# Finer-grained hand-offs in layer norm and the attention output projection, with reordered start-up loads and look-ahead projection slots

A Trainium2 kernel in raw Bass, reviewed for correctness before it was run.

## The reference

~~~python
import math
import jax
import jax.numpy as jnp
from jax import lax
import numpy as np
D_MODEL = 1024
BATCH = 1
SEQ = 1024
DEPTH = 2
DEC_BATCH = 8
DEC_SEQ = 1
PAST_LEN = 256
PAGE_SIZE = 128
N_A_LAYERS = DEPTH // 2
N_B_LAYERS = DEPTH - N_A_LAYERS
EXPAND = 2
D_INNER = EXPAND * D_MODEL
HEADDIM_A = 64
N_HEADS_A = D_INNER // HEADDIM_A
D_STATE = 128
N_GROUPS_A = 8
HEADS_PER_GROUP = N_HEADS_A // N_GROUPS_A
CONV_W = 4
CONV_DIM = D_INNER + 2 * N_GROUPS_A * D_STATE
IN_PROJ_A = D_INNER + CONV_DIM + N_HEADS_A
SSD_CHUNK = 128
DT_MIN = 0.001
DT_MAX = 0.1
HEAD_DIM_B = 64
N_HEADS_B = D_MODEL // (2 * HEAD_DIM_B)
QK_WIDTH_B = N_HEADS_B * 2 * HEAD_DIM_B
V_WIDTH_B = N_HEADS_B * 2 * HEAD_DIM_B
Q_BLOCK = 128
ROPE_THETA = 10000.0
D_FF = 4 * D_MODEL
DN_ALPHA = (2 * DEPTH) ** 0.25
DN_BETA = (8 * DEPTH) ** -0.25
LN_EPS = 1e-5
RMS_EPS = 1e-5
kernel_name = 'yoco_mamba2_diffattn_step'
def layer_norm(x, g, b):
    xf = x.astype(jnp.float32)
    mu = jnp.mean(xf, -1, keepdims=True)
    var = jnp.mean(jnp.square(xf - mu), -1, keepdims=True)
    return ((xf - mu) * lax.rsqrt(var + LN_EPS) * g + b).astype(x.dtype)
def rms_norm(x, g):
    xf = x.astype(jnp.float32)
    return (xf * lax.rsqrt(jnp.mean(xf * xf, -1, keepdims=True) + RMS_EPS) * g).astype(x.dtype)
def lambda_init_fn(layer):
    return 0.8 - 0.6 * math.exp(-0.3 * layer)
def rope(x, pos):
    half = HEAD_DIM_B // 2
    inv = ROPE_THETA ** (-jnp.arange(half, dtype=jnp.float32) / half)
    ang = pos.astype(jnp.float32)[:, None] * inv[None, :]
    cos = jnp.cos(ang)[None, :, None, None, :]
    sin = jnp.sin(ang)[None, :, None, None, :]
    xf = x.astype(jnp.float32)
    x1, x2 = xf[..., :half], xf[..., half:]
    return jnp.concatenate([x1 * cos - x2 * sin, x2 * cos + x1 * sin], -1).astype(x.dtype)
def causal_conv(xbc, prefix, w, b):
    xpad = jnp.concatenate([prefix.astype(xbc.dtype), xbc], axis=1)
    y = lax.conv_general_dilated(xpad, w[:, None, :].astype(xbc.dtype), window_strides=(1,),
                                 padding='VALID', dimension_numbers=('NWC', 'WIO', 'NWC'),
                                 feature_group_count=CONV_DIM)
    return y + b, xpad[:, -(CONV_W - 1):]
def ssd_scan(x, dt, a, bmat, cmat, h0):
    f32 = jnp.float32
    bt, l = x.shape[:2]
    q = math.gcd(l, SSD_CHUNK)
    nc = l // q
    G, R, P, N = N_GROUPS_A, HEADS_PER_GROUP, HEADDIM_A, D_STATE
    xs = (x.astype(f32) * dt[..., None]).reshape(bt, nc, q, G, R, P)
    da = jnp.moveaxis((dt * a).reshape(bt, nc, q, G, R), 2, -1)
    cs = jnp.cumsum(da, axis=-1)
    bm = bmat.astype(f32).reshape(bt, nc, q, G, N)
    cm = cmat.astype(f32).reshape(bt, nc, q, G, N)
    idx = jnp.arange(q)
    causal = idx[:, None] >= idx[None, :]
    decay = jnp.exp(jnp.where(causal, cs[..., :, None] - cs[..., None, :], -jnp.inf))
    cb = jnp.einsum('bclgn,bcsgn->bcgls', cm, bm)
    y_diag = jnp.einsum('bcgls,bcgrls,bcsgrp->bclgrp', cb, decay, xs)
    decay_to_end = jnp.exp(cs[..., -1:] - cs)
    chunk_states = jnp.einsum('bcsgn,bcgrs,bcsgrp->bcgrpn', bm, decay_to_end, xs)
    chunk_decay = jnp.exp(cs[..., -1])
    def step(h, inp):
        st, dec = inp
        return h * dec[..., None, None] + st, h
    h_final, h_prev = lax.scan(step, h0.astype(f32).reshape(bt, G, R, P, N),
                               (jnp.moveaxis(chunk_states, 1, 0), jnp.moveaxis(chunk_decay, 1, 0)))
    h_prev = jnp.moveaxis(h_prev, 0, 1)
    y_off = jnp.einsum('bclgn,bcgrpn,bcgrl->bclgrp', cm, h_prev, jnp.exp(cs))
    y = (y_diag + y_off).reshape(bt, l, N_HEADS_A, P)
    return y, h_final.reshape(bt, N_HEADS_A, P, N)
def mamba2_mixer(x, conv_prefix, h0, w_in, conv_w, conv_b, dt_bias, a_log, d_skip, norm_g, w_out):
    f32 = jnp.float32
    bt, l, _ = x.shape
    gn = N_GROUPS_A * D_STATE
    zxbcdt = x @ w_in
    z = zxbcdt[..., :D_INNER]
    xbc = zxbcdt[..., D_INNER:D_INNER + CONV_DIM]
    dt_raw = zxbcdt[..., D_INNER + CONV_DIM:]
    xbc, conv_state = causal_conv(xbc, conv_prefix, conv_w, conv_b)
    xbc = jax.nn.silu(xbc)
    xh = xbc[..., :D_INNER].reshape(bt, l, N_HEADS_A, HEADDIM_A)
    bmat = xbc[..., D_INNER:D_INNER + gn].reshape(bt, l, N_GROUPS_A, D_STATE)
    cmat = xbc[..., D_INNER + gn:].reshape(bt, l, N_GROUPS_A, D_STATE)
    dt = jax.nn.softplus(dt_raw.astype(f32) + dt_bias.astype(f32))
    a = -jnp.exp(a_log.astype(f32))
    y, h_final = ssd_scan(xh, dt, a, bmat, cmat, h0)
    y = y + d_skip.astype(f32)[:, None] * xh.astype(f32)
    y = y.reshape(bt, l, D_INNER) * jax.nn.silu(z.astype(f32))
    yg = y.reshape(bt, l, N_GROUPS_A, D_INNER // N_GROUPS_A)
    yg = yg * lax.rsqrt(jnp.mean(yg * yg, -1, keepdims=True) + RMS_EPS)
    y = (yg.reshape(bt, l, D_INNER) * norm_g).astype(x.dtype)
    return y @ w_out, conv_state, h_final.astype(x.dtype)
def shared_kv(h, w_kv, pos):
    bt, l, _ = h.shape
    kv = h @ w_kv
    k = rope(kv[..., :QK_WIDTH_B].reshape(bt, l, N_HEADS_B, 2, HEAD_DIM_B), pos)
    v = kv[..., QK_WIDTH_B:].reshape(bt, l, N_HEADS_B, 2 * HEAD_DIM_B)
    return k, v
def diff_attn_prompt(q, k, v, lam):
    b, s = q.shape[:2]
    nblk = s // Q_BLOCK
    scale = HEAD_DIM_B ** -0.5
    qb = jnp.moveaxis(q.reshape(b, nblk, Q_BLOCK, N_HEADS_B, 2, HEAD_DIM_B), 1, 0)
    kpos = jnp.arange(s)
    def block(args):
        qi, i = args
        sc = jnp.einsum('bqhmd,bkhmd->bhmqk', qi, k).astype(jnp.float32) * scale
        qpos = i * Q_BLOCK + jnp.arange(Q_BLOCK)
        sc = jnp.where(kpos[None, :] <= qpos[:, None], sc, -jnp.inf)
        p = jax.nn.softmax(sc, axis=-1)
        w = (p[:, :, 0] - lam * p[:, :, 1]).astype(v.dtype)
        return jnp.einsum('bhqk,bkhe->bqhe', w, v)
    out = lax.map(block, (qb, jnp.arange(nblk)))
    return jnp.moveaxis(out, 0, 1).reshape(b, s, N_HEADS_B, 2 * HEAD_DIM_B)
def diff_attn_sample(q, k_new, v_new, k_past, v_past, lam):
    t = q.shape[1]
    lp = k_past.shape[1]
    scale = HEAD_DIM_B ** -0.5
    sc_past = jnp.einsum('bqhmd,bkhmd->bhmqk', q, k_past).astype(jnp.float32)
    sc_new = jnp.einsum('bqhmd,bkhmd->bhmqk', q, k_new).astype(jnp.float32)
    tri = jnp.arange(t)[:, None] >= jnp.arange(t)[None, :]
    sc_new = jnp.where(tri, sc_new, -jnp.inf)
    p = jax.nn.softmax(jnp.concatenate([sc_past, sc_new], -1) * scale, axis=-1)
    w = (p[:, :, 0] - lam * p[:, :, 1]).astype(v_new.dtype)
    return (jnp.einsum('bhqk,bkhe->bqhe', w[..., :lp], v_past)
            + jnp.einsum('bhqk,bkhe->bqhe', w[..., lp:], v_new))
def diff_attention(x, k, v, k_past, v_past, pos, lam_init, w_q, lq1, lk1, lq2, lk2, subln_g, w_o):
    f32 = jnp.float32
    bt, l, _ = x.shape
    q = rope((x @ w_q).reshape(bt, l, N_HEADS_B, 2, HEAD_DIM_B), pos)
    lam = (jnp.exp(jnp.sum(lq1.astype(f32) * lk1.astype(f32)))
           - jnp.exp(jnp.sum(lq2.astype(f32) * lk2.astype(f32))) + lam_init)
    if k_past is None:
        o = diff_attn_prompt(q, k, v, lam)
    else:
        o = diff_attn_sample(q, k, v, k_past, v_past, lam)
    o = rms_norm(o, subln_g) * (1.0 - lam_init)
    return o.reshape(bt, l, V_WIDTH_B) @ w_o
def sq_relu_mlp(x, w_up, w_down):
    return jnp.square(jax.nn.relu(x @ w_up)) @ w_down
def trunk(x, pos, conv_init, ssm_init, k_past, v_past, p):
    conv_out, ssm_out = [], []
    k_sh, v_sh = None, None
    for layer in range(DEPTH):
        if layer < N_A_LAYERS:
            i = layer
            y, cst, hst = mamba2_mixer(x, conv_init[i], ssm_init[i], p['w_in_a'][i], p['conv_w_a'][i],
                                       p['conv_b_a'][i], p['dt_bias_a'][i], p['a_log_a'][i],
                                       p['d_skip_a'][i], p['norm_a'][i], p['w_out_a'][i])
            conv_out.append(cst)
            ssm_out.append(hst)
        else:
            if layer == N_A_LAYERS:
                k_sh, v_sh = shared_kv(x, p['w_kv'], pos)
            j = layer - N_A_LAYERS
            y = diff_attention(x, k_sh, v_sh, k_past, v_past, pos, lambda_init_fn(layer),
                               p['w_q_b'][j], p['lambda_q1_b'][j], p['lambda_k1_b'][j],
                               p['lambda_q2_b'][j], p['lambda_k2_b'][j], p['subln_b'][j], p['w_o_b'][j])
        x = layer_norm(DN_ALPHA * x + y, p['ln_g'][layer, 0], p['ln_b'][layer, 0])
        x = layer_norm(DN_ALPHA * x + sq_relu_mlp(x, p['w_up'][layer], p['w_down'][layer]),
                       p['ln_g'][layer, 1], p['ln_b'][layer, 1])
    return x, jnp.stack(conv_out), jnp.stack(ssm_out), k_sh, v_sh
def setup_inputs(seed: int = 0) -> dict:
    key = jax.random.key(seed)
    ks = jax.random.split(key, 32)
    f32 = jnp.float32
    n_pages = PAST_LEN // PAGE_SIZE
    n_phys = (DEC_BATCH * n_pages * 5) // 4
    def nrm(k, shape, scale):
        return jax.random.normal(k, shape, f32) * scale
    x_prompt = nrm(ks[0], (BATCH, SEQ, D_MODEL), 1.0)
    x_sample = nrm(ks[1], (DEC_BATCH, DEC_SEQ, D_MODEL), 1.0)
    state_conv = nrm(ks[2], (N_A_LAYERS, DEC_BATCH, CONV_W - 1, CONV_DIM), 1.0)
    state_ssm = nrm(ks[3], (N_A_LAYERS, DEC_BATCH, N_HEADS_A, HEADDIM_A, D_STATE), 0.1)
    cache_k = nrm(ks[4], (n_phys, PAGE_SIZE, N_HEADS_B, 2, HEAD_DIM_B), 1.0)
    cache_v = nrm(ks[5], (n_phys, PAGE_SIZE, N_HEADS_B, 2 * HEAD_DIM_B), 1.0)
    page_table = jax.random.permutation(ks[6], n_phys)[:DEC_BATCH * n_pages].reshape(
        DEC_BATCH, n_pages).astype(jnp.int32)
    w_in_a = nrm(ks[7], (N_A_LAYERS, D_MODEL, IN_PROJ_A), D_MODEL ** -0.5)
    conv_w_a = nrm(ks[8], (N_A_LAYERS, CONV_W, CONV_DIM), CONV_W ** -0.5)
    conv_b_a = nrm(ks[9], (N_A_LAYERS, CONV_DIM), 0.01)
    u = jax.random.uniform(ks[10], (N_A_LAYERS, N_HEADS_A), f32)
    dt0 = jnp.exp(u * (math.log(DT_MAX) - math.log(DT_MIN)) + math.log(DT_MIN))
    dt_bias_a = dt0 + jnp.log(-jnp.expm1(-dt0))
    a_log_a = jnp.log(jax.random.uniform(ks[11], (N_A_LAYERS, N_HEADS_A), f32, 1.0, 16.0))
    d_skip_a = 1.0 + nrm(ks[12], (N_A_LAYERS, N_HEADS_A), 0.1)
    norm_a = 1.0 + nrm(ks[13], (N_A_LAYERS, D_INNER), 0.02)
    w_out_a = nrm(ks[14], (N_A_LAYERS, D_INNER, D_MODEL), DN_BETA * D_INNER ** -0.5)
    w_kv = nrm(ks[15], (D_MODEL, QK_WIDTH_B + V_WIDTH_B), D_MODEL ** -0.5)
    w_q_b = nrm(ks[16], (N_B_LAYERS, D_MODEL, QK_WIDTH_B), D_MODEL ** -0.5)
    lambda_q1_b = nrm(ks[17], (N_B_LAYERS, HEAD_DIM_B), 0.1)
    lambda_k1_b = nrm(ks[18], (N_B_LAYERS, HEAD_DIM_B), 0.1)
    lambda_q2_b = nrm(ks[19], (N_B_LAYERS, HEAD_DIM_B), 0.1)
    lambda_k2_b = nrm(ks[20], (N_B_LAYERS, HEAD_DIM_B), 0.1)
    subln_b = 1.0 + nrm(ks[21], (N_B_LAYERS, 2 * HEAD_DIM_B), 0.02)
    w_o_b = nrm(ks[22], (N_B_LAYERS, V_WIDTH_B, D_MODEL), DN_BETA * V_WIDTH_B ** -0.5)
    w_up = nrm(ks[23], (DEPTH, D_MODEL, D_FF), D_MODEL ** -0.5)
    w_down = nrm(ks[24], (DEPTH, D_FF, D_MODEL), DN_BETA * D_FF ** -0.5)
    ln_g = 1.0 + nrm(ks[25], (DEPTH, 2, D_MODEL), 0.02)
    ln_b = nrm(ks[26], (DEPTH, 2, D_MODEL), 0.01)
    return {'x_prompt': x_prompt, 'x_sample': x_sample, 'state_conv': state_conv,
            'state_ssm': state_ssm, 'cache_k': cache_k, 'cache_v': cache_v,
            'page_table': page_table, 'w_in_a': w_in_a, 'conv_w_a': conv_w_a,
            'conv_b_a': conv_b_a, 'dt_bias_a': dt_bias_a, 'a_log_a': a_log_a,
            'd_skip_a': d_skip_a, 'norm_a': norm_a, 'w_out_a': w_out_a, 'w_kv': w_kv,
            'w_q_b': w_q_b, 'lambda_q1_b': lambda_q1_b, 'lambda_k1_b': lambda_k1_b,
            'lambda_q2_b': lambda_q2_b, 'lambda_k2_b': lambda_k2_b, 'subln_b': subln_b,
            'w_o_b': w_o_b, 'w_up': w_up, 'w_down': w_down, 'ln_g': ln_g, 'ln_b': ln_b}
def reference(x_prompt, x_sample, state_conv, state_ssm, cache_k, cache_v, page_table,
              w_in_a, conv_w_a, conv_b_a, dt_bias_a, a_log_a, d_skip_a, norm_a, w_out_a,
              w_kv, w_q_b, lambda_q1_b, lambda_k1_b, lambda_q2_b, lambda_k2_b, subln_b, w_o_b,
              w_up, w_down, ln_g, ln_b):
    params = dict(w_in_a=w_in_a, conv_w_a=conv_w_a, conv_b_a=conv_b_a, dt_bias_a=dt_bias_a,
                  a_log_a=a_log_a, d_skip_a=d_skip_a, norm_a=norm_a, w_out_a=w_out_a,
                  w_kv=w_kv, w_q_b=w_q_b, lambda_q1_b=lambda_q1_b, lambda_k1_b=lambda_k1_b,
                  lambda_q2_b=lambda_q2_b, lambda_k2_b=lambda_k2_b, subln_b=subln_b, w_o_b=w_o_b,
                  w_up=w_up, w_down=w_down, ln_g=ln_g, ln_b=ln_b)
    bp, sp = x_prompt.shape[:2]
    pos_p = jnp.arange(sp)
    conv0 = jnp.zeros((N_A_LAYERS, bp, CONV_W - 1, CONV_DIM), x_prompt.dtype)
    ssm0 = jnp.zeros((N_A_LAYERS, bp, N_HEADS_A, HEADDIM_A, D_STATE), x_prompt.dtype)
    y_prompt, conv_p, ssm_p, k_p, v_p = trunk(x_prompt, pos_p, conv0, ssm0, None, None, params)
    bd, ts = x_sample.shape[:2]
    n_pages = page_table.shape[1]
    pos_s = PAST_LEN + jnp.arange(ts)
    k_past = cache_k[page_table].reshape(bd, n_pages * PAGE_SIZE, N_HEADS_B, 2, HEAD_DIM_B)
    v_past = cache_v[page_table].reshape(bd, n_pages * PAGE_SIZE, N_HEADS_B, 2 * HEAD_DIM_B)
    y_sample, conv_s, ssm_s, k_s, v_s = trunk(x_sample, pos_s, state_conv, state_ssm,
                                              k_past, v_past, params)
    return (y_prompt, y_sample, conv_p, ssm_p, k_p, v_p, conv_s, ssm_s, k_s, v_s)
_drawn_inputs = setup_inputs
def setup_inputs(seed=0):
    import zlib
    import numpy as np
    out = dict(_drawn_inputs(seed))
    spreads = {}
    factors = {'conv_b_a': 3.533,
     'd_skip_a': 2.964,
     'norm_a': 21.035,
     'lambda_q1_b': 4.343,
     'lambda_k1_b': 8.0,
     'lambda_q2_b': 8.0,
     'lambda_k2_b': 8.0,
     'subln_b': 24.693}
    for name, (base, spread) in spreads.items():
        noise = np.random.default_rng([zlib.crc32(name.encode()), seed]).standard_normal(out[name].shape)
        drawn = base * np.exp(spread * noise) if base else spread * noise
        out[name] = jnp.asarray(drawn.astype(out[name].dtype))
    for name, factor in factors.items():
        out[name] = (out[name] * factor).astype(out[name].dtype)
    return out
~~~

## The kernel before

This version passed the check below.

Parts that the change does not touch are left out, as marked.

~~~python
import math
from contextlib import ExitStack
import numpy as np
import concourse.bass as bass
from concourse import mybir
F32 = mybir.dt.float32
F32R = mybir.dt.float32r
BF16 = mybir.dt.bfloat16
I32 = mybir.dt.int32
ALU = mybir.AluOpType
ACT = mybir.ActivationFunctionType
AX = mybir.AxisListType
P = 128
D = 1024
SEQ = 1024
NB = 8
T = SEQ + NB
NCH = 3
CW = T // NCH
KD = D // P
D_INNER = 2048
GN = 1024
HEADS_A = 32
GROUPS = 8
R = HEADS_A // GROUPS
CHUNK = 128
CHUNKS = SEQ // CHUNK
CONV_DIM = D_INNER + 2 * GN
CONV_W = 4
HEADS_B = 8
HD = 64
D_FF = 4096
PAST = 256
PAGES = PAST // P
PHYS = NB * PAGES * 5 // 4
ALPHA = 4.0 ** 0.25
EPS = 1e-5
LAM_INIT = 0.8 - 0.6 * math.exp(-0.3)
SCALE = HD ** -0.5
FFB = D_FF // 512
MIX_HEAD_JOBS, MIX_HEAD_UNITS = 6, 6
MIX_JOBS, MIX_UNITS = 4 + 8 + 2, 4 + 2 + 2
ATT_JOBS, ATT_UNITS = 3 + 8, 3 + 1
ATT_HEAD_JOBS, ATT_HEAD_UNITS = 5, 5
MLP_JOBS, MLP_UNITS = FFB * 12, FFB * 8
J_MIX, U_MIX = 1, 1
J_MLP0, U_MLP0 = J_MIX + GROUPS * MIX_JOBS, U_MIX + GROUPS * MIX_UNITS
J_ATT, U_ATT = J_MLP0 + MLP_JOBS, U_MLP0 + MLP_UNITS
J_MLP1, U_MLP1 = J_ATT + HEADS_B * ATT_JOBS, U_ATT + HEADS_B * ATT_UNITS
UNITS = U_MLP1 + MLP_UNITS
QK_FILL = {1: ((0, 0),), 2: ((0, 1),), 3: ((0, 2),), 4: ((1, 0),), 5: ((1, 1),), 6: ((1, 2),)}
Z_FILL = {3: ((0, 0),), 4: ((0, 1), (0, 2)), 5: ((1, 0),), 6: ((1, 1),), 7: ((1, 2),)}
S_STEP = 2
UP_ORDER = [(j, c) for j in range(4) for c in range(NCH)]
UP_ORDER_AFTER_NORM = [(j, c) for c in range(NCH) for j in range(2)] + UP_ORDER[6:]
N_CONST = 9
N_ATTC = 7
N_OUTS = 1 + NCH
def half_of(m):
    return slice(HD * m, HD * m + HD)
class Place:
    def __init__(self, job0, unit0, i=0, jobs=0, units=0):
        assert units % 2 == 0
        self.j, self.u = job0, unit0
        self.i, self.dj, self.du = i, jobs, units
    def job(self, n=1):
        j = self.i * self.dj + self.j
        self.j += n
        return j + 1, 3 * j
    def unit(self):
        u = self.u
        self.u += 1
        return u % 2, self.i * self.du + u + 1
def program(nc, a, o):
    with ExitStack() as ctx:
        def sb(name, shape, dt=F32, into=None):
            return (into or ctx).enter_context(nc.sbuf_tensor(name, shape, dt))
        def sem(name):
            return ctx.enter_context(nc.semaphore(name))
# ... lines 80 to 175 left out
        jb = ctx.enter_context(nc.psum_tensor("jb", [P, NCH, 512], F32))
        aux = ctx.enter_context(nc.psum_tensor("aux", [P, 5, 512], F32))
        csd = nc.dram_tensor("csd", [2, HEADS_A, T + NB], F32, kind="Internal").ap()
        kgat = nc.dram_tensor("kgat", [NB * PAGES, P, D], F32, kind="Internal").ap()
        vgat = nc.dram_tensor("vgat", [NB * PAGES, P, D], F32, kind="Internal").ap()
# ... lines 181 to 184 left out
        chunk_full = sem("chunk_full")
        bank_free = [sem(f"bank_free{c}") for c in range(NCH)]
        names = """const_in attc_in x_hi x_ready outs ptab_in gathered
            dt_raw dt_abs dt_exp dt_soft a_neg cs_hi cs_lo cs_stored tok_ps tok_cp end_ps cd_done dte_arg dte_exp tok_done
            sel_done pg_ready csg_in scv_in cnew_full cnew_out pre_full conv_done tanh_done xbc_done z_full z_done bc_full bc_used a_hi a_lo
            h_zero ssd_in ssd_off ssd_b bt_ready e2_ready d_ready e_ready m_ready h_done h_out
            s_in bcs_full dec_ready bb_full cb_full s_new s_out
            yg_ready sq_done sq_sum rms_full rms_sqrt rms_inv rms_scale yn_ready y_hi y_lo
            relu_done h_sq h_ready
            ln_sum ln_mu ln_cent ln_sq ln_add ln_var ln_std ln_inv ln_scale ln_norm ln_hi ln_lo
            lam_sum lam_exp lam_done raw_full perm_full rope_done qk_hi k_low k_twin k_out raw_v vt_ps vt_hi vt_ready v_out
            s_full nmax_ready p_ready w_ready wt_ps wt_hi wt_ready pv_full o_half o_ready
            qb_full pk_in ssc_ready qkn_ready srow_full snm_ready sexp_ready sp_ready wsm_full wsm_ready pv_in so_full o_smp
            osq_done orms_full orms_sqrt orms_inv orms_scale on_ready""".split()
        s = {n: sem(n) for n in names}
        block = ctx.enter_context(nc.Block())
        @block.sync
        def _(sp):
            for k in range(KD):
                if k < 2:
                    sp.dma_start(wraw[:, k], a["wstream"][k]).then_inc(raw_in[k], 16)
                sp.dma_start(acc[:, k], a["xT"][:, k]).then_inc(x_in[k], 16)
            for dst, name in ((ident, "ident"), (ones, "ones"), (lnp, "lnp"), (row127, "row127"),
                              (capm, "capm"), (pall, "par"), (a32, "a32"), (scanm, "scanm")):
                sp.dma_start(dst[:], a[name]).then_inc(s["const_in"], 16)
            sp.dma_start(pre[0:8, 0, 4:772], a["sel"]).then_inc(s["const_in"], 16)
            pages = [sp.value_load(a["ptab"][0:1, k:k + 1], min_val=0, max_val=PHYS - 1) for k in range(NB * PAGES)]
            for k, page in enumerate(pages):
                sp.wait_ge(w_split, k + 1)
                sp.dma_start(wraw[:, k % 2], a["wstream"][k + 2]).then_inc(raw_in[k % 2], 16)
                for gathered, cache in ((kgat, a["cache_k"]), (vgat, a["cache_v"])):
                    sp.dma_start(gathered[k], cache[bass.ds(page, 1)].rearrange("a p d -> (a p) d")).then_inc(s["gathered"], 16)
            with sp.Fori(NB * PAGES // 2, (UNITS - 3) // 2) as i:
                for k in range(2):
                    sp.wait_ge(w_split, 2 * i + k + 1)
                    sp.dma_start(wraw[:, k], a["wstream"][2 * i + (k + 2)]).then_inc(raw_in[k], 16)
            sp.wait_ge(w_split, UNITS - 2)
            sp.dma_start(wraw[:, 0], a["wstream"][UNITS - 1]).then_inc(raw_in[0], 16)
            sp.wait_ge(s["outs"], 16 * N_OUTS)
        @block.gpsimd
        def _(pool):
            def split(slot, loaded, begun):
                pool.wait_ge(raw_in[slot], loaded)
                if begun is not None:
                    pool.wait_ge(unit_begun, begun)
                nc.gpsimd.tensor_tensor(wh[slot][:].rearrange("p k m -> p (k m)"), wraw[:, slot].rearrange("p k m -> p (k m)"),
                                        one[:].to_broadcast([P, 8 * P]), ALU.mult)
                pool.drain()
                nc.gpsimd.tensor_tensor(wl[slot][:], wraw[:, slot], wh[slot][:].bitcast(F32),
                                        ALU.subtract).then_inc(w_split, 1)
            nc.gpsimd.memset(one[:], 1.0)
            pool.drain()
# ... lines 237 to 243 left out
        def _(pe):
            mm = nc.tensor.matmul
            def chunk_of(place, c, j, kt, rh, rlo):
                slot, credits, _ = place
                pe.wait_ge(bank_free[c], credits)
# ... lines 249 to 255 left out
                last.then_inc(chunk_full, 1)
            def unit(at):
                slot, nth = at.unit()
                pe.wait_ge(w_split, nth)
                return slot
            def jobs(at, n, kt, rh, rlo):
                for j in range(n):
                    if (j * kt) % 8 == 0:
# ... lines 264 to 280 left out
            def dt_by_token():
                pe.wait_ge(s["const_in"], 16 * N_CONST)
                pe.wait_ge(s["sel_done"], 1)
                pe.wait_ge(s["cs_hi"], 1)
# ... lines 285 to 315 left out
            def scan_group(at, n, out):
# ... lines 317 to 332 left out
                for c in range(CHUNKS):
# ... lines 334 to 339 left out
                    for t in range(2):
                        mm(aux[:, 2, t * 128:128 + t * 128], selt[:, t], csg[:, cols], start=True, stop=True)
                    nc.tensor.transpose(aux[:, 2, 256:384], xbc[:, 2, cols], ident[:]).then_inc(s["ssd_in"], 1)
                    if c:
                        pe.wait_ge(s["h_done"], 8 * n + c)
# ... lines 345 to 390 left out
            def layer_norm(l):
                for c in range(NCH):
                    pe.wait_ge(s["ln_sum"], 3 * l + c + 1)
                    mm(aux[:, c, 0:CW], ones[:, 0:P], ln0[:, c * CW:(c + 1) * CW], start=True, stop=True).then_inc(s["ln_mu"], 1)
                def variance(c):
                    pe.wait_ge(s["ln_add"], 3 * l + c + 1)
# ... lines 397 to 461 left out
            def project_head(at, n, new, fin):
# ... lines 463 to 472 left out
                if fin:
                    pe.wait_ge(s["ssc_ready"], p + 1)
                    mm(aux[0:16, 0, 256:257], qkn[:].rearrange("p m b -> p (m b)"), one[:], start=True, stop=True)
                    for g in range(PAGES):
                        last = nc.tensor.transpose(aux[0:16, 0, g * 128:(g + 1) * 128],
                                                   ssc[:, g].rearrange("p m b -> p (m b)"), ident[:])
                    last.then_inc(s["srow_full"], 1)
                if new:
                    pe.wait_ge(s["rope_done"], 2 * n + 1)
                    perm_of(2 * n + 2, raw_k)
                    chunk_of(vp, 1, 0, KD, xh, xl)
                if fin:
                    pe.wait_ge(s["sp_ready"], p + 1)
# ... lines 486 to 492 left out
                    for b in range(NB):
                        for g in range(PAGES):
                            last = mm(aux[:, 1, 32 + b:33 + b], past[:, b * PAGES + g], wsm[:, g, b:b + 1],
                                      start=(g == 0), stop=(g == PAGES - 1))
                    last.then_inc(s["so_full"], 1)
                if new:
                    chunk_of(vp, 2, 0, KD, xh, xl)
                if fin:
                    rms_sums(p, "orms_full", "osq_done", pp, 1)
                if new:
                    pe.wait_ge(s["raw_v"], n + 1)
                    for c in range(8):
                        last = nc.tensor.transpose(aux[:, 3 + c // 4, (c % 4) * 128:(c % 4) * 128 + 128],
                                                   raw[:, c * 128:(c + 1) * 128], ident[:])
                    last.then_inc(s["vt_ps"], 1)
                if fin:
                    rms_spread(p, "orms_scale", "orms_inv")
                if fin:
                    pe.wait_ge(s["a_lo"], p + 1)
                    jobs(at, 8, 1, ah, al)
            def attend(at, n, ahead):
                def scores(i):
                    rows = slice(i * 128, (i + 1) * 128)
                    width = (i + 1) * 128
                    for m_ in range(2):
                        if i == 0 and m_ == 0:
                            pe.wait_ge(s["k_twin"], 64 * n + 64)
                        if i:
                            pe.wait_ge(s["p_ready"], 16 * n + 2 * i + m_ - 1)
                        for c0 in range(0, width, 512):
                            w = min(512, width - c0)
                            out = aux[:, 2 * m_ + c0 // 512, 0:w]
                            diag = c0 + w == width
                            for p, kk in enumerate((k2h, k2l)):
                                last = mm(out, q2[m_][:, rows], kk[m_][:, c0:c0 + w], start=(p == 0),
                                          stop=(p == 1 and not diag))
                            if diag:
                                last = mm(aux[:, 2 * m_ + c0 // 512, w - 128:w], mbf[:, 0], mbf[:, 1],
                                          start=False, stop=True)
                        last.then_inc(s["s_full"], 1)
                def turn(i):
                    pe.wait_ge(s["w_ready"], 8 * n + i + 1)
                    for k in range(i + 1):
                        last = nc.tensor.transpose(jb[:, k // 4, (k % 4) * 128:(k % 4) * 128 + 128],
                                                   pp[:, k * 128:(k + 1) * 128], ident[:])
                    last.then_inc(s["wt_ps"], 1)
                def values(i):
# ... lines 540 to 544 left out
                    last.then_inc(s["pv_full"], 1)
                def fill(place, c):
                    slot, credits, _ = place
                    pe.wait_ge(bank_free[(c - 1) % NCH], credits + (c > 0))
                    for k in range(KD):
                        for w, x, p in ((wh, xh, 0), (wh, xl, 1), (wl, xh, 2)):
# ... lines 551 to 588 left out
        def _(act):
# ... lines 590 to 592 left out
            for k in range(KD):
                act.wait_ge(x_in[k], 16)
                af(xh[:, k], acc[:, k], ACT.Copy).then_inc(s["x_hi"], 1)
            act.dma_start(o["conv_old"], a["conv_keep"]).then_inc(s["outs"], 16)
            act.wait_ge(s["const_in"], 16 * N_CONST)
            af(selh[:], pre[0:8, 0, 4:516].rearrange("p (r c) -> p r c", r=R), ACT.Copy)
            af(selt[:], pre[0:8, 0, 516:772].rearrange("p (r c) -> p r c", r=2), ACT.Copy).then_inc(s["sel_done"], 1)
            for c in range(NCH):
                act.wait_ge(chunk_full, c + 1)
                last = af(dtx[:, c * CW:(c + 1) * CW], jb[0:HEADS_A, c, 0:CW], ACT.Identity, bias=a32[:, 0:1])
                last.then_inc(bank_free[c], 1)
            af(a32[:, 2:3], a32[:, 1:2], ACT.Exp).then_inc(s["dt_raw"], 1)
            act.wait_ge(s["dt_abs"], 1)
            af(dtt[:], dtt[:], ACT.Exp, scale=-1.0)
            act.drain()
            af(dtt[:], dtt[:], ACT.Ln, bias=1.0).then_inc(s["dt_exp"], 1)
            act.wait_ge(s["dt_soft"], 1)
            af(csh[:], cs[:], ACT.Copy).then_inc(s["cs_hi"], 1)
            act.wait_ge(s["tok_ps"], 1)
            af(tok[:, 0:2], aux[:, 0].rearrange("p (k c h) -> p k c h", k=2, c=CHUNKS), ACT.Copy).then_inc(s["tok_cp"], 1)
            act.wait_ge(s["end_ps"], 1)
            af(tok[:, 3], aux[:, 1, 0:256].rearrange("p (c h) -> p c h", c=CHUNKS), ACT.Exp).then_inc(s["cd_done"], 1)
# ... lines 615 to 620 left out
            act.wait_ge(s["tok_done"], 1)
            def take(c, done, dst, func, **kw):
                act.wait_ge(chunk_full, done + c + 1)
                af(dst, jb[:, c, 0:CW], func, **kw).then_inc(bank_free[c], 1)
            def norm_sums(p):
                for t in range(2):
# ... lines 627 to 631 left out
            def norm_hi(p):
                for t in range(2):
                    act.wait_ge(s["yn_ready"], 2 * p + t + 1)
                    af(yh[:, t], y[:, t], ACT.Copy).then_inc(s["y_hi"], 1)
            def project_group(at, n, fin):
                if fin:
# ... lines 638 to 644 left out
                for t in range(4):
# ... lines 646 to 654 left out
                    if t == 0 and fin:
                        act.wait_ge(s["cnew_out"], 16 * n)
                    af(cnew[:, t], pre[:, t % 2, 4 + SEQ - 3:4 + T], ACT.Copy).then_inc(s["pre_full"], 1)
                    if t == 0 and fin:
                        norm_root(n - 1)
                    act.wait_ge(s["conv_done"], 4 * n + t + 1)
                    af(pre[:, t % 2, 4:4 + T], ct[:], ACT.Tanh).then_inc(s["tanh_done"], 1)
                    if t == 1 and fin:
                        norm_hi(n - 1)
                act.wait_ge(s["pre_full"], 4 * n + 4)
                act.dma_start(o["conv_new"][:, bass.ds(n, 1)].rearrange("p a t k -> p (a t) k"), cnew[:]).then_inc(s["cnew_out"], 16)
            def scan_group(at, n, out):
# ... lines 667 to 672 left out
                for c in range(CHUNKS):
                    x = 8 * n + c
                    act.wait_ge(s["ssd_in"], x + 1)
                    af(e2[:], aux[:, 2, 0:256], ACT.Exp).then_inc(s["e2_ready"], 1)
                    af(bt[:], aux[:, 2, 256:384], ACT.Copy).then_inc(s["bt_ready"], 1)
                    act.wait_ge(s["d_ready"], x + 1)
                    af(dm[:, 0], dm[:, 0], ACT.Exp).then_inc(s["e_ready"], 1)
# ... lines 680 to 692 left out
                    if c == S_STEP:
                        act.wait_ge(s["bcs_full"], n + 1)
                        v = aux[:, 4, 0:32].rearrange("p (t c) -> p t c", t=2)
                        af(dec[:], v[:, :, 0:8], ACT.Exp)
                        af(dts[:], v[:, :, 8:16], ACT.Copy).then_inc(s["dec_ready"], 1)
                    if c == 7:
                        act.wait_ge(s["s_new"], n + 1)
                        for t in range(2):
                            act.dma_start(o["ssm_s"][:, bass.ds(2 * n + t, 1)].rearrange("p a b n -> p (a b) n"),
                                          pre[:, t, 4:4 + SEQ].rearrange("p (b n) -> p b n", b=NB)).then_inc(s["s_out"], 16)
                act.wait_ge(s["h_done"], 8 * n + 8)
                act.dma_start(o["ssm_p"][:, bass.ds(n, 1)].rearrange("p a q -> p (a q)"), hst[:]).then_inc(s["h_out"], 16)
# ... lines 705 to 714 left out
            def layer_norm(l):
# ... lines 716 to 720 left out
                def root(c):
                    act.wait_ge(s["ln_var"], 3 * l + c + 1)
                    af(rstd[:, 0, 3 * c:3 * c + 3], aux[:, c, 500:503], ACT.Sqrt, bias=eps[:]).then_inc(s["ln_std"], 1)
                def shift(c):
                    for k in range(KD):
                        act.wait_ge(s["ln_norm"], 24 * l + 8 * c + k + 1)
                        cols = slice(c * CW, (c + 1) * CW)
                        dst = xh if l < 3 else acc
                        af(dst[:, k, cols], acc[:, k, cols], ACT.Identity, bias=lnp[:, l, 1, k:k + 1]).then_inc(s["ln_hi"], 1)
                    if l == 3:
                        act.wait_ge(s["ln_hi"], 24 * l + 8 * c + 8)
                        act.dma_start(o["yT"][:, :, c * CW:(c + 1) * CW], acc[:, :, c * CW:(c + 1) * CW]).then_inc(s["outs"], 16)
                for c in (0, 1):
                    for g in (0, 1):
                        squares(c, g)
                root(0)
                root(1)
                for g in (0, 1):
                    squares(2, g)
                root(2)
                if l == 1:
                    for dst, name in ((cos, "cos"), (sin, "sin"), (perm, "perm"), (mbf, "mbf"), (subg, "subg"),
                                      (pair, "pair")):
                        act.dma_start(dst[:], a[name]).then_inc(s["attc_in"], 16)
                    act.dma_start(lamv, a["lamv"].partition_broadcast(P)).then_inc(s["attc_in"], 16)
                for c in range(NCH):
                    shift(c)
            def mlp(layer):
                j0 = (J_MLP0, J_MLP1)[layer]
                hb = layer * FFB
                def up(at, b, block_, order=UP_ORDER):
                    _, done = at.job(4)
                    for x, (j, c) in enumerate(order):
                        e = block_ * 12 + x
                        if not isinstance(e, int) or e >= 4:
                            act.wait_ge(s["h_ready"], e - 3)
                        act.wait_ge(chunk_full, done + x + 1)
                        af(rl[:, x % 4], jb[:, x % 3, 0:CW], ACT.Relu).then_inc(bank_free[x % 3], 1)
                        act.drain()
                        af(hh[b][:, j, c * CW:(c + 1) * CW], rl[:, x % 4], ACT.Square).then_inc(s["h_sq"], 1)
                up(Place(j0, 0), 0, hb, UP_ORDER_AFTER_NORM)
                with act.Fori(0, FFB // 2 - 1) as i:
                    at = Place(j0 + 4, 0, i, 24, 0)
                    up(at, 1, hb + 2 * i + 1)
                    at.job(8)
                    act.wait_ge(s["relu_done"], layer * (FFB - 1) + 2 * i + 1)
                    up(at, 0, hb + 2 * i + 2)
                    at.job(8)
                    act.wait_ge(s["relu_done"], layer * (FFB - 1) + 2 * i + 2)
                up(Place(j0 + 4 + 24 * (FFB // 2 - 1), 0), 1, hb + FFB - 1)
# ... lines 771 to 782 left out
            def project_head(at, n, new, fin):
# ... lines 784 to 787 left out
                if new:
                    act.wait_ge(s["rope_done"], 2 * n + 1)
                    for m_ in range(2):
                        af(q2[m_][half_of(m_)], rot[half_of(m_), 0:SEQ], ACT.Copy).then_inc(s["qk_hi"], 1)
                if fin:
                    act.wait_ge(s["snm_ready"], p + 1)
                    af(srow[0:16, 0:257], srow[0:16, 0:257], ACT.Exp, scale=SCALE, bias=st[0:16, 4:5],
                       accum_out=st[0:16, 5:6]).then_inc(s["sexp_ready"], 1)
                if new:
                    act.wait_ge(s["rope_done"], 2 * n + 2)
                    for m_ in range(2):
                        af(k2h[m_][half_of(m_)], rot[half_of(m_), 0:SEQ], ACT.Copy).then_inc(s["qk_hi"], 1)
                    act.wait_ge(s["qk_hi"], 4 * n + 4)
                    twin(k2h)
                    act.dma_start(o["kT"][:, bass.ds(n, 1)].rearrange("p a t -> p (a t)"), rot[:]).then_inc(s["k_out"], 16)
                if new:
                    _, done = at.job()
                    for c in (0, 1):
                        take(c, done, raw[:, c * CW:(c + 1) * CW], ACT.Copy)
                    act.wait_ge(s["k_low"], 2 * n + 2)
                    twin(k2l)
                if fin:
                    act.wait_ge(s["o_smp"], p + 1)
                    af(pp[:, 0:T], ob[:], ACT.Square).then_inc(s["osq_done"], 1)
                if new:
                    take(2, done, raw[:, 2 * CW:T], ACT.Copy)
                    act.drain().then_inc(s["raw_v"], 1)
                    act.wait_ge(s["raw_v"], n + 1)
                    act.dma_start(o["vT"][:, bass.ds(n, 1)].rearrange("p a t -> p (a t)"), raw[:]).then_inc(s["v_out"], 16)
                if fin:
                    act.wait_ge(s["orms_full"], p + 1)
                    af(rstd[:, 0], aux[:, 0, 0:9], ACT.Sqrt, bias=eps[:]).then_inc(s["orms_sqrt"], 1)
                if new:
                    act.wait_ge(s["vt_ps"], n + 1)
                    af(vth[:], aux[:, 3:5].rearrange("p a (b c) -> p (a b) c", b=4), ACT.Copy).then_inc(s["vt_hi"], 1)
                if fin:
                    act.wait_ge(s["on_ready"], p + 1)
                    af(ah[:, 0], ob[:], ACT.Copy).then_inc(s["a_hi"], 1)
                    at.job(8)
            def attend(at, n, ahead):
                act.dma_start(past[:], kgat[:, :, bass.ds(n * P, P)].rearrange("g t d -> t g d")).then_inc(s["pk_in"], 16)
                def output(i):
                    act.wait_ge(s["pv_full"], 8 * n + i + 1)
                    af(ob[:, i * 128:(i + 1) * 128], aux[:, 4, 0:128], ACT.Copy).then_inc(s["o_half"], 1)
                for i in range(8):
                    width = (i + 1) * 128
                    if i:
                        act.wait_ge(s["wt_ps"], 8 * n + i)
                    for m_ in range(2):
                        e = 16 * n + 2 * i + m_
                        act.wait_ge(s["nmax_ready"], e + 1)
                        src = aux[:, 2 * m_:2 * m_ + 2].rearrange("p a b -> p (a b)")[:, 0:width]
                        af(pp[:, m_ * 1024:m_ * 1024 + width], src, ACT.Exp, scale=SCALE,
                           bias=st[:, m_:m_ + 1], accum_out=st[:, 2 + m_:3 + m_]).then_inc(s["p_ready"], 1)
                    if i:
                        if i >= 2:
                            output(i - 2)
                        af(wt[:, 0:i, 0], jb[:, 0:2].rearrange("p a (b c) -> p (a b) c", b=4)[:, 0:i],
                           ACT.Copy).then_inc(s["wt_hi"], 1)
                    if ahead:
                        for j, c in QK_FILL.get(i, ()):
                            if (j, c) == (0, 0):
                                act.wait_ge(s["v_out"], 16 * n + 16)
                                act.wait_ge(s["k_out"], 16 * n + 16)
                            if c == 0:
                                _, done = at.job()
                            act.wait_ge(chunk_full, done + c + 1)
                            af((raw, raw_k)[j][:, c * CW:(c + 1) * CW], jb[:, 2, 0:CW], ACT.Copy).then_inc(bank_free[c], 1)
                            if c == NCH - 1:
                                act.drain().then_inc(s["raw_full"], 1)
                output(6)
                act.wait_ge(s["wt_ps"], 8 * n + 8)
                af(wt[:, :, 0], jb[:, 0:2].rearrange("p a (b c) -> p (a b) c", b=4), ACT.Copy).then_inc(s["wt_hi"], 1)
                output(7)
            at = Place(J_ATT, 0)
            _, done = at.job(2)
            for x, (j, c) in enumerate(UP_ORDER_AFTER_NORM[0:6]):
                act.wait_ge(chunk_full, done + x + 1)
                af((raw, raw_k)[j][:, c * CW:(c + 1) * CW], jb[:, x % 3, 0:CW], ACT.Copy).then_inc(bank_free[x % 3], 1)
            act.drain().then_inc(s["raw_full"], 2)
            project_head(at, 0, True, False)
# ... lines 869 to 884 left out
        def _(dve):
# ... lines 886 to 891 left out
            for k in range(KD):
                dve.wait_ge(s["x_hi"], k + 1)
                tt(xl[:, k], acc[:, k], f(xh[:, k]), ALU.subtract).then_inc(s["x_ready"], 1)
                drain()
                ts(acc[:, k], acc[:, k], ALPHA, None, ALU.mult)
            dve.wait_ge(s["const_in"], 16 * N_CONST)
            ts(pall[:, :, 0:20], pall[:, :, 0:20], 0.5, None, ALU.mult)
            dve.wait_ge(s["dt_raw"], 1)
            stt(dtt[:], dtx[:, 0:T], -1.0, dtx[:, 0:T], ALU.mult, ALU.max).then_inc(s["dt_abs"], 1)
            ts(a32[:, 3:4], a32[:, 2:3], -1.0, None, ALU.mult)
            dve.wait_ge(s["dt_exp"], 1)
# ... lines 903 to 909 left out
            dve.wait_ge(s["cs_hi"], 1)
            tt(csl[:], cs[:], f(csh[:]), ALU.subtract).then_inc(s["cs_lo"], 1)
            dve.wait_ge(s["cd_done"], 1)
            tt(tok[:, 2], aux[:, 1, 0:256].rearrange("p (c h) -> p c h", c=CHUNKS), tok[:, 0], ALU.subtract)
# ... lines 914 to 917 left out
            def add_job(at, k):
                _, done = at.job()
                for c in range(NCH):
                    cols = slice(c * CW, (c + 1) * CW)
                    dve.wait_ge(chunk_full, done + c + 1)
                    tt(acc[:, k, cols], jb[:, c, 0:CW], acc[:, k, cols], ALU.add).then_inc(bank_free[c], 1)
            def accumulate(at):
                for k in range(KD):
                    add_job(at, k)
                drain()
            def accumulate_last(at):
                for k in range(KD):
                    _, done = at.job()
                    for c in range(NCH):
                        cols = slice(c * CW, (c + 1) * CW)
                        dve.wait_ge(chunk_full, done + c + 1)
                        tt(acc[:, k, cols], jb[:, c, 0:CW], acc[:, k, cols], ALU.add).then_inc(bank_free[c], 1)
                        drain()
                        if k == 1:
# ... lines 937 to 971 left out
            def norm_lo(p):
                for t in range(2):
                    dve.wait_ge(s["y_hi"], 2 * p + t + 1)
                    tt(yl[:, t], y[:, t], f(yh[:, t]), ALU.subtract).then_inc(s["y_lo"], 1)
            def project_group(at, n, fin):
                nc.vector.tensor_copy(pg[:], pall[:, bass.ds(n, 1)].rearrange("p a k -> p (a k)"))
# ... lines 978 to 1080 left out
            def layer_norm(l):
                def centre(c):
                    dve.wait_ge(s["ln_mu"], 3 * l + c + 1)
                    for g in (0, 1):
                        v = acc[:, 4 * g:4 * g + 4, c * CW:(c + 1) * CW]
                        tt(v, v, aux[:, c, 0:CW].unsqueeze(1).to_broadcast([P, 4, CW]), ALU.subtract).then_inc(s["ln_cent"], 1)
                def add_squares(c):
                    dve.wait_ge(s["ln_sq"], 6 * l + 2 * c + 2)
                    tt(lnq[:, c % 2, 0:4], lnq[:, c % 2, 0:4], lnq[:, c % 2, 4:8], ALU.add).then_inc(s["ln_add"], 1)
                def invert_root(c):
                    dve.wait_ge(s["ln_std"], 3 * l + c + 1)
                    nc.vector.reciprocal(rstd[:, 1, 3 * c:3 * c + 3], rstd[:, 0, 3 * c:3 * c + 3]).then_inc(s["ln_inv"], 1)
                def scale(c):
                    dve.wait_ge(s["ln_scale"], 3 * l + c + 1)
                    for k in range(KD):
                        v = acc[:, k, c * CW:(c + 1) * CW]
                        stt(v, v, lnp[:, l, 0, k:k + 1], aux[:, c, 0:CW], ALU.mult, ALU.mult).then_inc(s["ln_norm"], 1)
                def low(c):
                    if l < 3:
                        for k in range(KD):
                            cols = slice(c * CW, (c + 1) * CW)
                            dve.wait_ge(s["ln_hi"], 24 * l + 8 * c + k + 1)
                            last = stt(xl[:, k, cols], acc[:, k, cols], lnp[:, l, 1, k:k + 1], f(xh[:, k, cols]), ALU.add, ALU.subtract)
                        last.then_inc(s["ln_lo"], 1)
                drain()
                centre(0)
                centre(1)
                add_squares(0)
                centre(2)
                invert_root(0)
                add_squares(1)
                drain()
                scale(0)
                invert_root(1)
                add_squares(2)
                low(0)
                scale(1)
                invert_root(2)
                low(1)
                scale(2)
                low(2)
                if l < 3:
                    drain()
                    for k in range(KD):
                        ts(acc[:, k], acc[:, k], lnp[:, l, 1, k:k + 1], ALPHA, ALU.add, ALU.mult)
                    drain()
            def mlp(layer):
                j0 = (J_MLP0, J_MLP1)[layer]
                hb = layer * FFB
                def up(at, b, block_, order=UP_ORDER):
                    at.job(4)
                    for x, (j, c) in enumerate(order):
                        cols = slice(c * CW, (c + 1) * CW)
                        dve.wait_ge(s["h_sq"], block_ * 12 + x + 1)
                        tt(rl[:, x % 4], rl[:, x % 4], rl[:, x % 4], ALU.mult)
                        drain()
                        tt(hl[b][:, j, cols], rl[:, x % 4], f(hh[b][:, j, cols]), ALU.subtract).then_inc(s["h_ready"], 1)
                def down(at):
                    accumulate(at)
# ... lines 1140 to 1169 left out
            def rope(n, j):
# ... lines 1171 to 1182 left out
                for m_ in range(2):
# ... lines 1184 to 1186 left out
                    else:
                        tt(k2l[m_][own], rot[own, 0:SEQ], f(k2h[m_][own]), ALU.subtract).then_inc(s["k_low"], 1)
                drain()
            def project_head(at, n, new, fin):
# ... lines 1191 to 1224 left out
                    drain().then_inc(s["wsm_ready"], 1)
                    tt(smp[:, 2], smp[:, 2], wsm[:, 2], ALU.mult)
                    drain()
                if new and not fin:
                    rope(n, 1)
                if fin:
                    if new:
                        rope(n, 1)
                    dve.wait_ge(s["so_full"], p + 1)
                    tt(ob[:, SEQ:T], aux[:, 1, 32:40], smp[:, 2], ALU.add)
                    drain().then_inc(s["o_smp"], 1)
                if new:
                    at.job()
                    dve.wait_ge(s["raw_v"], n + 1)
                    nc.vector.tensor_copy(smp[:, 2], raw[:, SEQ:T])
                if fin:
                    invert(p, "orms_sqrt", "orms_inv")
                    dve.wait_ge(s["orms_scale"], p + 1)
                    stt(ob[:], ob[:], subg[:, 0:1], aux[:, 0:3].rearrange("p a b -> p (a b)")[:, 0:T], ALU.mult, ALU.mult)
                    drain().then_inc(s["on_ready"], 1)
                if new:
                    dve.wait_ge(s["vt_hi"], n + 1)
                    tt(vtl[:], aux[:, 3:5].rearrange("p a (b c) -> p (a b) c", b=4), f(vth[:]), ALU.subtract)
                    drain().then_inc(s["vt_ready"], 1)
                if fin:
                    dve.wait_ge(s["a_hi"], p + 1)
                    tt(al[:, 0], ob[:], f(ah[:, 0]), ALU.subtract)
                    drain().then_inc(s["a_lo"], 1)
                    if new:
                        accumulate(at)
                    else:
                        accumulate_last(at)
            def attend(n):
                def output(i):
                    dve.wait_ge(s["o_half"], 8 * n + i + 1)
                    v = ob[:, i * 128:(i + 1) * 128]
                    tt(v, aux[:, 4, 128:256], v, ALU.add).then_inc(s["o_ready"], 1)
                def low(i):
                    dve.wait_ge(s["wt_hi"], 8 * n + i + 1)
                    tt(wt[:, 0:i + 1, 1], jb[:, 0:2].rearrange("p a (b c) -> p (a b) c", b=4)[:, 0:i + 1],
                       f(wt[:, 0:i + 1, 0]), ALU.subtract)
                    drain().then_inc(s["wt_ready"], 1)
                for i in range(8):
                    width = (i + 1) * 128
                    for m_ in range(2):
                        e = 16 * n + 2 * i + m_
# ... lines 1271 to 1282 left out
                    drain()
                    stt(pp[:, 0:width], pp[:, 0:width], st[:, 2:3], pp[:, 1024:1024 + width], ALU.mult, ALU.add)
                    drain().then_inc(s["w_ready"], 1)
                    if 2 <= i < 7:
# ... lines 1287 to 1302 left out
_OUT_SHAPES = {
# ... lines 1304 to 1350 left out
def _layout(v):
# ... lines 1352 to 1403 left out
    d["cos"] = np.tile(np.cos(ang).astype(np.float32), (4, 1))
    d["sin"] = np.tile(np.sin(ang).astype(np.float32), (4, 1))
# ... lines 1406 to 1422 left out
def kernel(**inputs):
# ... lines 1424 to 1427 left out
    a = {k[3:]: nc.dram_tensor(k, w.shape, mybir.dt.from_np(w.dtype), kind="ExternalInput").ap() for k, w in arrays.items()}
    o = {k: nc.dram_tensor(f"out_{k}", shape, F32, kind="ExternalOutput").ap() for k, shape in _OUT_SHAPES.items()}
# ... lines 1430 to 1450 left out
~~~

## The change

The change shortens several waits between engines without altering the arithmetic. The attention output is now normalised, split into high and low parts, and handed to the output projection one 344-column chunk at a time, so TensorE can start on the first chunk early. In layer norm, ScalarE shifts chunk 0 before taking the last root, and VectorE inverts that root before scaling chunk 1. The constants are loaded earlier in start-up, and the next head's query and key projections fill attention steps 2 to 7 instead of 1 to 6.

~~~diff
--- before.py
+++ after.py
@@ -47,9 +47,9 @@
 J_MLP0, U_MLP0 = J_MIX + GROUPS * MIX_JOBS, U_MIX + GROUPS * MIX_UNITS
 J_ATT, U_ATT = J_MLP0 + MLP_JOBS, U_MLP0 + MLP_UNITS
 J_MLP1, U_MLP1 = J_ATT + HEADS_B * ATT_JOBS, U_ATT + HEADS_B * ATT_UNITS
 UNITS = U_MLP1 + MLP_UNITS
-QK_FILL = {1: ((0, 0),), 2: ((0, 1),), 3: ((0, 2),), 4: ((1, 0),), 5: ((1, 1),), 6: ((1, 2),)}
+QK_FILL = {2: ((0, 0),), 3: ((0, 1),), 4: ((0, 2),), 5: ((1, 0),), 6: ((1, 1),), 7: ((1, 2),)}
 Z_FILL = {3: ((0, 0),), 4: ((0, 1), (0, 2)), 5: ((1, 0),), 6: ((1, 1),), 7: ((1, 2),)}
 S_STEP = 2
 UP_ORDER = [(j, c) for j in range(4) for c in range(NCH)]
 UP_ORDER_AFTER_NORM = [(j, c) for c in range(NCH) for j in range(2)] + UP_ORDER[6:]
@@ -199,16 +199,19 @@
         s = {n: sem(n) for n in names}
         block = ctx.enter_context(nc.Block())
         @block.sync
         def _(sp):
+            def constants():
+                for dst, name in ((ident, "ident"), (ones, "ones"), (lnp, "lnp"), (row127, "row127"),
+                                  (capm, "capm"), (pall, "par"), (a32, "a32"), (scanm, "scanm")):
+                    sp.dma_start(dst[:], a[name]).then_inc(s["const_in"], 16)
+                sp.dma_start(pre[0:8, 0, 4:772], a["sel"]).then_inc(s["const_in"], 16)
             for k in range(KD):
                 if k < 2:
                     sp.dma_start(wraw[:, k], a["wstream"][k]).then_inc(raw_in[k], 16)
                 sp.dma_start(acc[:, k], a["xT"][:, k]).then_inc(x_in[k], 16)
-            for dst, name in ((ident, "ident"), (ones, "ones"), (lnp, "lnp"), (row127, "row127"),
-                              (capm, "capm"), (pall, "par"), (a32, "a32"), (scanm, "scanm")):
-                sp.dma_start(dst[:], a[name]).then_inc(s["const_in"], 16)
-            sp.dma_start(pre[0:8, 0, 4:772], a["sel"]).then_inc(s["const_in"], 16)
+                if k == 1:
+                    constants()
             pages = [sp.value_load(a["ptab"][0:1, k:k + 1], min_val=0, max_val=PHYS - 1) for k in range(NB * PAGES)]
             for k, page in enumerate(pages):
                 sp.wait_ge(w_split, k + 1)
                 sp.dma_start(wraw[:, k % 2], a["wstream"][k + 2]).then_inc(raw_in[k % 2], 16)
@@ -507,10 +510,17 @@
                     last.then_inc(s["vt_ps"], 1)
                 if fin:
                     rms_spread(p, "orms_scale", "orms_inv")
                 if fin:
-                    pe.wait_ge(s["a_lo"], p + 1)
-                    jobs(at, 8, 1, ah, al)
+                    slot = unit(at)
+                    place = (slot, *at.job())
+                    for c in range(NCH):
+                        pe.wait_ge(s["a_lo"], 3 * p + c + 1)
+                        chunk_of(place, c, 0, 1, ah, al)
+                    for j in range(1, KD):
+                        place = (slot, *at.job())
+                        for c in range(NCH):
+                            chunk_of(place, c, j, 1, ah, al)
             def attend(at, n, ahead):
                 def scores(i):
                     rows = slice(i * 128, (i + 1) * 128)
                     width = (i + 1) * 128
@@ -736,15 +746,16 @@
                 root(0)
                 root(1)
                 for g in (0, 1):
                     squares(2, g)
+                shift(0)
                 root(2)
                 if l == 1:
                     for dst, name in ((cos, "cos"), (sin, "sin"), (perm, "perm"), (mbf, "mbf"), (subg, "subg"),
                                       (pair, "pair")):
                         act.dma_start(dst[:], a[name]).then_inc(s["attc_in"], 16)
                     act.dma_start(lamv, a["lamv"].partition_broadcast(P)).then_inc(s["attc_in"], 16)
-                for c in range(NCH):
+                for c in (1, 2):
                     shift(c)
             def mlp(layer):
                 j0 = (J_MLP0, J_MLP1)[layer]
                 hb = layer * FFB
@@ -820,10 +831,11 @@
                 if new:
                     act.wait_ge(s["vt_ps"], n + 1)
                     af(vth[:], aux[:, 3:5].rearrange("p a (b c) -> p (a b) c", b=4), ACT.Copy).then_inc(s["vt_hi"], 1)
                 if fin:
-                    act.wait_ge(s["on_ready"], p + 1)
-                    af(ah[:, 0], ob[:], ACT.Copy).then_inc(s["a_hi"], 1)
+                    for c in range(NCH):
+                        act.wait_ge(s["on_ready"], 3 * p + c + 1)
+                        af(ah[:, 0, c * CW:(c + 1) * CW], ob[:, c * CW:(c + 1) * CW], ACT.Copy).then_inc(s["a_hi"], 1)
                     at.job(8)
             def attend(at, n, ahead):
                 act.dma_start(past[:], kgat[:, :, bass.ds(n * P, P)].rearrange("g t d -> t g d")).then_inc(s["pk_in"], 16)
                 def output(i):
@@ -1113,10 +1125,10 @@
                 scale(0)
                 invert_root(1)
                 add_squares(2)
                 low(0)
+                invert_root(2)
                 scale(1)
-                invert_root(2)
                 low(1)
                 scale(2)
                 low(2)
                 if l < 3:
@@ -1239,18 +1251,23 @@
                     nc.vector.tensor_copy(smp[:, 2], raw[:, SEQ:T])
                 if fin:
                     invert(p, "orms_sqrt", "orms_inv")
                     dve.wait_ge(s["orms_scale"], p + 1)
-                    stt(ob[:], ob[:], subg[:, 0:1], aux[:, 0:3].rearrange("p a b -> p (a b)")[:, 0:T], ALU.mult, ALU.mult)
-                    drain().then_inc(s["on_ready"], 1)
+                    for c in range(NCH):
+                        cols = slice(c * CW, (c + 1) * CW)
+                        stt(ob[:, cols], ob[:, cols], subg[:, 0:1], aux[:, 0:3].rearrange("p a b -> p (a b)")[:, cols],
+                            ALU.mult, ALU.mult).then_inc(s["on_ready"], 1)
+                if fin:
+                    drain()
+                    for c in range(NCH):
+                        cols = slice(c * CW, (c + 1) * CW)
+                        dve.wait_ge(s["a_hi"], 3 * p + c + 1)
+                        tt(al[:, 0, cols], ob[:, cols], f(ah[:, 0, cols]), ALU.subtract).then_inc(s["a_lo"], 1)
                 if new:
                     dve.wait_ge(s["vt_hi"], n + 1)
                     tt(vtl[:], aux[:, 3:5].rearrange("p a (b c) -> p (a b) c", b=4), f(vth[:]), ALU.subtract)
                     drain().then_inc(s["vt_ready"], 1)
                 if fin:
-                    dve.wait_ge(s["a_hi"], p + 1)
-                    tt(al[:, 0], ob[:], f(ah[:, 0]), ALU.subtract)
-                    drain().then_inc(s["a_lo"], 1)
                     if new:
                         accumulate(at)
                     else:
                         accumulate_last(at)
~~~

## The check

The check is the build for the chip, then a run in the instruction-level simulator with its race detector on. The run must end, and the outputs must be finite and agree with the reference within bounds. The ways it can end:

A. it passes
B. a data race: two accesses to the same memory (SBUF, PSUM or DRAM) that nothing orders, a PSUM bank conflict among them
C. a semaphore race: a wait that different increments can meet, or an increment or clear that is not ordered with a wait and can change what the wait sees
D. deadlock or hang: instructions wait on each other for ever, whether the build finds the cycle, the simulator stops, or the run times out
E. NaN or inf turns up in an output or on the way
F. wrong values: finite, but they differ from the reference by more than the check allows
G. a read of memory that was never written or still holds another tile's data, or an access out of bounds
H. the build refuses the kernel: no space, an operand or instruction that the hardware rules do not allow, or a check of the builder such as low-precision accumulation
I. the chip stops the program with an error

## The review, before the run

**Output projection hand-off (highest risk).** Three semaphores go from one increment per head to three.
- `on_ready`: VectorE issues three `stt(...).then_inc`, and ScalarE waits for `3 * p + c + 1`.
- `a_hi`: ScalarE issues three copies, and VectorE waits for `3 * p + c + 1`.
- `a_lo`: VectorE issues three subtracts, and TensorE waits for `3 * p + c + 1` before `chunk_of(place, c, 0, 1, ah, al)`.

For p = 0 the thresholds are 1, 2, 3, and for p = 7 they are 22, 23, 24. Each semaphore has one incrementing engine, working in order. No visible wait still uses the old `p + 1`.

Chunk c of the matmul reads only columns `c*CW:(c+1)*CW` of `ah` and `al`. `ah` is covered through `a_hi` and then `a_lo`. Jobs 1 to 7 follow the third wait.

VectorE rereads `ob` after `drain()`. The `ob` chunks are disjoint, so ScalarE may read chunk 0 while VectorE writes chunk 1. The next overwrite of `ob` (`output(0)`) needs `pv_full`, which TensorE raises only after waiting for `a_lo` at 3p+3.

**VectorE order: `al` now precedes `vtl`.** `a_lo` no longer implies that `aux[:, 3:5]` has been read.
- TensorE next writes `jb`, not `aux`.
- Job 1 needs `bank_free` from `accumulate`, which comes after `vtl`.
- Head 0 runs `new` without `fin` and never had an `a_lo` wait, so `vt_ready` must already protect these banks.

No cycle appears. ScalarE does `vth` before its `on_ready` loop, and TensorE does the transposes and `rms_spread` before its `a_lo` wait.

**Unit and job counts.** The expanded loop calls `unit(at)` once and `at.job()` eight times, as `jobs(at, 8, 1, ...)` must have done for kt = 1. `unit_begun` is incremented in code not shown. The value projection already calls `chunk_of` outside `jobs`, so the increment most likely sits there. Had it been in `jobs`, GpSimd would stall.

**Layer norm.** ScalarE now runs `squares(2)`, `shift(0)`, `root(2)`. VectorE runs `scale(0)`, `invert_root(1)`, `add_squares(2)`, `low(0)`, `invert_root(2)`, `scale(1)`.
- `shift(0)` needs only `scale(0)`.
- `add_squares(2)` needs `squares(2)`, which still precedes `shift(0)`.
- `low(0)` needs `shift(0)`.
- `root(2)` needs the variance after `add_squares(2)`.
- `invert_root(2)` needs `root(2)`.

The chain is acyclic whether TensorE spreads chunk 1 before or after variance 2, because `invert_root(1)` precedes both. `ln_hi` still counts 8c+k+1 in chunk order. `root(2)` reads bank 2 after `centre(2)` has finished there, and the spread into bank 2 waits for the inverse. `rstd` columns are disjoint by chunk. For l = 3 the shift writes only its own columns of `acc`.

**QK_FILL.** Six fills in the same order leave job, unit and `chunk_full` numbering unchanged. All of them use `jb` bank 2, while transposes use banks 0 and 1. `fill` waits for the previous evacuation.

At i = 7 ScalarE copies the fill after `wt` for step 6 and before `output(6)`. TensorE must therefore issue it before anything that needs `wt_hi` 8. That holds if its loop treats step 7 like the others.

`raw` and `raw_k` are overwritten only after the `v_out` and `k_out` waits. The last head has no fills, so no hazard elsewhere leaned on a fill at step 1. This is the least trustworthy place, since TensorE's loop is hidden: a loop stopping at 6 would hang ScalarE on `chunk_full`.

**Start-up loads.** There are still nine `const_in` DMAs, waited for at `16 * N_CONST`. `x_in` and `raw_in` are separate semaphores, and no DMA gains an unordered partner.

**Shapes and numerics.** Chunked `aux[:, 0:3]` reads cover 0:344, 344:688 and 688:1032 of the same flattened view. The arithmetic is the same per element.

Chances: A 86%, B 4%, C 1%, D 6%, E 0.5%, F 1%, G 0.5%, H 1%, I 0%.

Forecast: A

## The result

The version passed the check.

## Which parts matter

Each of these was run through the same check:

- the change without its part at lines 203 to 210 (from `for k in range(KD):`) of the kernel before: passed the check
- the change without its part at lines 824 to 1118 (from `act.wait_ge(s["on_ready"], p + 1)`) of the kernel before: failed with a data race ("RaceCondition: Single-core race (core 0) / READ(ob) without proper synchronization with prior op WRITE(ob) which is DVE instruction #2115, but this READ is only synchronized with DVE instructions through #2114. / Prior Instruction I-13725 : DVE TensorScalarPtr out=[dt.float32@ob_set+344:[[1032, 128], [1, 344]]] in=[dt.float32@ob_set+344:[[1032, 128], [1, 344]], dt.float32@subg_set:[[1, 128], [1, 1]], dt.float32@aux_set+344:[[2560, 128], [1, 344]]] op0=AluOpType.mult reverse0=False op1=AluOpType.mult reverse1=False apply_transpose=False is_tensor_scalar_a")
- the change without its part at lines 1243 to 1252 (from `stt(ob[:], ob[:], subg[:, 0:1], aux[:, 0:3].rearrange("p a b -> p (a b`) of the kernel before: read memory that it had not written, or went out of bounds ("RuntimeError: Attempt to read data for sbuf tensor ah (id: 57) accessed memory that's potentially conflicting with /   - raw_k (line 77, ")

## Why

**The attention output hand-off.** Three edits have to agree here: VectorE's chunked writes, ScalarE's chunked copies and TensorE's chunked matmuls.

VectorE attaches each `on_ready` increment to the `stt` that writes chunk c of `ob`. ScalarE waits for `3 * p + c + 1` before copying that chunk into `ah`. VectorE waits for the same count of `a_hi` before writing that chunk of `al`, and TensorE waits for it on `a_lo`. For p = 0 the thresholds are 1, 2, 3, and for p = 7 they are 22, 23, 24. Each semaphore has one producing engine, which works through the chunks in order, so count c + 1 can only mean chunks 0 to c of that head.

Two runs show that the edits depend on each other:

- **Old ScalarE code.** With `act.wait_ge(s["on_ready"], p + 1)` and a copy of all of `ob[:]`, the run failed with a data race. The tool names the prior write as `ob_set+344`, which is chunk 1, with the read synchronised only one VectorE instruction short of it. For p = 0 the count 1 covers chunk 0 alone. This part also restored VectorE's old layer norm order, but the message concerns `ob`.
- **Old VectorE code.** One `on_ready` per head lets ScalarE copy only chunk 0 before it waits for 2. That copy raises `a_hi` to 1, which satisfies VectorE's old wait of `p + 1`, and the old subtract reads all of `ah`. The tool reports a read of `ah` in memory that potentially conflicts with `raw_k`. This account of the read is an inference, since the message names the tensor and not the instruction.

TensorE's part was not run alone. From the counts, an old `a_lo` wait of `p + 1` would be met at 2 for p = 1 by head 0's three increments, before any new `al` existed.

VectorE's subtract rereads its own `ob`, and the `drain()` between the two loops orders that.

**`al` before `vtl`.** ScalarE copies `vth` before its `on_ready` loop, so VectorE's later wait for `vt_hi` closes no cycle. TensorE's second output job needs `bank_free` from `accumulate`, which follows `vtl`. The read of `aux[:, 3:5]` is therefore finished well before the next attention scores.

**Layer norm.** ScalarE's `shift(0)` needs only `scale(0)`. In the unchanged VectorE order `scale(0)` stands before `add_squares(2)`, and the earlier version passed. So TensorE's spread of chunk 0 cannot depend on the variance of chunk 2, and placing `shift(0)` before `root(2)` is safe.

The limit is one chunk further. ScalarE would have `shift(1)` ahead of `root(2)`, while VectorE has `invert_root(2)` ahead of `scale(1)`. ScalarE would then wait for `scale(1)` and VectorE for `root(2)`, for ever (not run).

**Look-ahead fills.** `QK_FILL` keeps six fills in the same order, so the `chunk_full` and `bank_free` counts do not move. Step 7 is still inside `range(8)`, so the last fill is taken before `output(6)`. The TensorE loop that issues the fills is left out of the text, and the pass is the evidence for it.

**Constants.** There are still nine increments against `16 * N_CONST`. The version without this reordering also passed, so correctness does not rest on it.

**Not settled.** `QK_FILL`, the ScalarE layer norm order and the TensorE loop were each not run alone.

## On a chip

The Trainium skill's PSUM page says that any two engines on the same bank and 32-partition quadrant at once raise a collision error, two reads included. Nothing shown says whether the race detector covers two reads that overlap in time. Nothing shown measures whether the finer hand-offs save time on a chip.

## The review in hindsight

The forecast was right. The deciding step was counting `on_ready`, `a_hi` and `a_lo` as three increments per head against `3 * p + c + 1`, and then noting that "No visible wait still uses the old `p + 1`". Both failing part-runs restore one side of exactly that agreement.

There is one real gap. The review treated `ah` as private memory, while the tool message says its bytes potentially conflict with `raw_k`. The allocations are left out, so the overlap could not be read directly, but the helper's `into` parameter hinted at scoped tensors. For `raw_k` the missing check comes out safe as far as the printed code shows; the body of `rope` is left out, and the message breaks off after `raw_k`, so it may have named other tensors. VectorE finishes `rope(n, 1)` before it raises `on_ready`, so ScalarE writes `ah` after that use of `raw_k`. `raw_k` is refilled only by jobs that TensorE issues after the output projection.

The review named `QK_FILL` as the least trustworthy place because TensorE's loop was hidden. No separate run tested it, so that ranking is neither confirmed nor refuted. On `unit_begun` it could only say "most likely", and the pass shows that GpSimd did not stall for want of it.

## What to carry to other kernels

When one completion signal per item becomes several per item, list every producer and every wait of that semaphore and change them together: each mixed version that was run here failed. An old threshold can still be met, only too early, so the failure may be a race or a read of unwritten memory instead of a hang. Check that each consumer reads only the slice its count covers, and ask whether the unwritten rest of the buffer shares bytes with another tensor.
